# A change to a kernel

A Trainium2 kernel in raw Bass. Each change is traced through the code before it is run; then its result is given, and at the end why.

## The inputs

From the reference program:

~~~python
D_MODEL = 1024
BATCH = 1
SEQ = 512
DEPTH = 2
N_MIXERS = 2
N_POOL_LAYERS = (DEPTH + 1) // 2
N_SSM_LAYERS = DEPTH // 2
RMS_EPS = 1e-5
POOL_WINDOWS = (2, 4, 8, 16)
N_POOL_GROUPS = len(POOL_WINDOWS)
POOL_GROUP = D_MODEL // N_POOL_GROUPS
SSM_EXPAND = 2
D_INNER = SSM_EXPAND * D_MODEL
HEAD_DIM = 64
N_HEADS = D_INNER // HEAD_DIM
N_GROUPS = 4
HEADS_PER_GROUP = N_HEADS // N_GROUPS
D_STATE = 128
CONV_K = 4
CHUNK = 128
CONV_DIM = D_INNER + 2 * N_GROUPS * D_STATE
IN_PROJ_DIM = D_INNER + CONV_DIM + N_HEADS
D_FF = 4 * D_MODEL
kernel_name = "pool_ssd_interleaved_hybrid"
_drawn_inputs = setup_inputs
def setup_inputs(seed: int = 0) -> dict:
    key = jax.random.key(seed)
    ks = jax.random.split(key, 20)
    f32 = jnp.float32
    nrm = lambda k, shape, scale: jax.random.normal(k, shape, f32) * scale
    x = jax.random.normal(ks[0], (BATCH, SEQ, D_MODEL), f32)
    norm_mix_g = 1.0 + nrm(ks[1], (DEPTH, D_MODEL), 0.05)
    norm_mlp_g = 1.0 + nrm(ks[2], (DEPTH, D_MODEL), 0.05)
    pool_w = nrm(ks[3], (N_POOL_LAYERS, N_POOL_GROUPS, POOL_GROUP, POOL_GROUP), POOL_GROUP ** -0.5)
    pool_b = nrm(ks[4], (N_POOL_LAYERS, D_MODEL), 0.02)
    pool_scale = 0.5 + nrm(ks[5], (N_POOL_LAYERS, D_MODEL), 0.05)
    ssm_w_in = nrm(ks[6], (N_SSM_LAYERS, D_MODEL, IN_PROJ_DIM), D_MODEL ** -0.5)
    ssm_conv_w = nrm(ks[7], (N_SSM_LAYERS, CONV_K, CONV_DIM), CONV_K ** -0.5)
    ssm_conv_b = nrm(ks[8], (N_SSM_LAYERS, CONV_DIM), 0.02)
    dt0 = jnp.exp(jax.random.uniform(ks[9], (N_SSM_LAYERS, N_HEADS), f32)
                  * (math.log(0.1) - math.log(0.001)) + math.log(0.001))
    ssm_dt_bias = dt0 + jnp.log(-jnp.expm1(-dt0))
    ssm_a_log = jnp.log(jax.random.uniform(ks[10], (N_SSM_LAYERS, N_HEADS), f32, 1.0, 16.0))
    ssm_d = 1.0 + nrm(ks[11], (N_SSM_LAYERS, N_HEADS), 0.1)
    ssm_norm_g = 1.0 + nrm(ks[12], (N_SSM_LAYERS, D_INNER), 0.05)
    ssm_w_out = nrm(ks[13], (N_SSM_LAYERS, D_INNER, D_MODEL), D_INNER ** -0.5)
    mlp_w1 = nrm(ks[14], (DEPTH, D_MODEL, D_FF), D_MODEL ** -0.5)
    mlp_w2 = nrm(ks[15], (DEPTH, D_FF, D_MODEL), D_FF ** -0.5)
    final_g = 1.0 + nrm(ks[16], (D_MODEL,), 0.05)
    return {"x": x, "norm_mix_g": norm_mix_g, "norm_mlp_g": norm_mlp_g,
            "pool_w": pool_w, "pool_b": pool_b, "pool_scale": pool_scale,
            "ssm_w_in": ssm_w_in, "ssm_conv_w": ssm_conv_w, "ssm_conv_b": ssm_conv_b,
            "ssm_dt_bias": ssm_dt_bias, "ssm_a_log": ssm_a_log, "ssm_d": ssm_d,
            "ssm_norm_g": ssm_norm_g, "ssm_w_out": ssm_w_out,
            "mlp_w1": mlp_w1, "mlp_w2": mlp_w2, "final_g": final_g}
def setup_inputs(seed=0):
    import zlib
    import numpy as np
    out = dict(_drawn_inputs(seed))
    spreads = {}
    factors = {'pool_b': 4.522, 'ssm_conv_b': 3.929}
    for name, (base, spread) in spreads.items():
        noise = np.random.default_rng([zlib.crc32(name.encode()), seed]).standard_normal(out[name].shape)
        drawn = base * np.exp(spread * noise) if base else spread * noise
        out[name] = __import__('jax').numpy.asarray(drawn.astype(out[name].dtype))
    for name, factor in factors.items():
        out[name] = (out[name] * factor).astype(out[name].dtype)
    return out
~~~

## The kernel

This version passes the check below. Parts that the changes do not touch are left out, as marked.

~~~python
from contextlib import ExitStack
import concourse.bass as bass
from concourse import mybir
from concourse.alu_op_type import AluOpType as ALU
F32 = mybir.dt.float32
F32R = mybir.dt.float32r
BF16 = mybir.dt.bfloat16
ACT = mybir.ActivationFunctionType
P = 128
TOK = 512
D_MODEL = 1024
KD = D_MODEL // P
# ... lines 13 to 15 left out
HEADS, HD, GROUPS, CHUNKS, CONV_K = 32, 64, 4, 4, 4
HPG = HEADS // GROUPS
GT = HPG * HD // P
D_INNER = HEADS * HD
# ... lines 20 to 24 left out
BLK = 16
# ... lines 26 to 39 left out
                  ("dt_bias", 32), ("a_log", 32)):
    COLS[_name] = _at
    _at += _n
N_PARAMS = _at
# ... lines 44 to 49 stand in the diff
T_STAT_END, T_NORM_END = 12, 15
T_OUT = GT + 8
HALF = TOK // 2
FIRST, SECOND = slice(0, HALF), slice(HALF, TOK)
# ... lines 54 to 65 left out
def slots(g):
    return PER_GROUP if g < GROUPS - 1 else GT + 16
def half_acc(t):
    return slot_of(GROUPS - 1, T_OUT) + 2 * (t - T_OUT)
def build(nc, xt, x_tok, pooling, weights, dt_weights, params, consts, out_first, out_second):
    ctx = ExitStack()
    with ctx:
        sem = lambda name: ctx.enter_context(nc.semaphore(name))
        at = [nc.sbuf_base + 63 & ~63]
        def sb(name, shape, dtype=F32, offset=None):
            size = 4
            for n in shape[1:]:
                size *= n
            where = at[0] if offset is None else offset
            if offset is None:
                at[0] += size + 31 & ~31
            t = nc.alloc_sbuf_tensor_at(name, shape, dtype, offset=where)
            return t, where
        h, _ = sb("residual", [P, KD, TOK])
# ... lines 85 to 87 left out
        hg, _ = sb("scaled_residual", [P, KD, TOK], F32, o_xlo)
        rows, _ = sb("output_rows", [P, CHUNKS, D_MODEL], F32, o_xhi)
# ... lines 90 to 92 left out
        yx, _ = sb("y_accumulated", [P, BLK, TOK], F32, o_lo)
        zs, _ = sb("z_silu", [P, BLK, TOK], F32, o_hi)
        xn, _ = sb("x_token", [P, CHUNKS, D_MODEL], F32, o_hi)
        junk, _ = sb("x_token_squares", [P, D_MODEL], F32, o_lo)
        pools, _ = sb("pooling_matrices", [P, 2, len(WINDOWS), P + REACH], F32, o_lo + 4 * D_MODEL)
        o_zeros = o_lo + 4 * D_MODEL + 8 * len(WINDOWS) * (P + REACH)
        zeros, _ = sb("zeros", [P, TOK], BF16, o_zeros)
        pooled_by, _ = sb("pooling_normed", [P, CHUNKS, len(WINDOWS), P + REACH], F32, o_zeros + 2 * TOK)
        raw, _ = sb("w_raw", [P, 2, 1024])
        whi, _ = sb("w_hi", [P, 2, 1024], F32R)
        whi_f = whi[:, :, :].bitcast(F32)
        wlo, _ = sb("w_lo", [P, 2, 1024], F32R)
        prm, _ = sb("params", [P, N_PARAMS])
        cst, _ = sb("constants", [P, 3 * P + HEADS])
        ones, upper, ident = (cst[:, i * P:(i + 1) * P] for i in range(3))
        gather4 = cst[:, 3 * P:]
        r_tok, _ = sb("rstd_token", [P, CHUNKS])
        bias, _ = sb("pool_bias", [P, KD])
        tmp, _ = sb("tmp", [P, 2, TOK])
        sq, o_sq = sb("squares", [P, GT, TOK])
        ssq, _ = sb("square_sum", [P, TOK])
        rstd, _ = sb("rstd", [P, TOK])
        bf, _ = sb("b_feature", [P, TOK])
        cf, _ = sb("c_feature", [P, 2, TOK])
        xact, _ = sb("x_conv", [P, GT, TOK])
        xdt, _ = sb("x_dt", [P, CHUNKS, TOK])
        bt, _ = sb("b_token", [P, CHUNKS, P])
        cbm, _ = sb("cb_masked", [P, CHUNKS, P])
        dec, _ = sb("x_dt_decayed", [P, 2, TOK])
        mbuf, _ = sb("m", [P, 2, HPG * P])
        e2, _ = sb("decay_in", [P, 2, GT, P])
# ... lines 124 to 135 stand in the diff
        adt, _ = sb("a_dt", hd4)
# ... lines 137 to 144 stand in the diff
        acs_f, _ = sb("a_cs_feature", [HEADS, TOK], F32, o_sq)
        eacs_f, _ = sb("exp_a_cs_feature", [HEADS, TOK], F32, o_sq + TOK * 4)
        mean_rest, _ = sb("mean_square_of_first_tiles", [P, CHUNKS])
        total_first = sq[:, 2, FIRST]
        rstd_half = sq[:, 3, FIRST]
        assert at[0] <= nc.sbuf_usable_end, (at[0], nc.sbuf_usable_end)
        acs_dram = nc.dram_tensor("acs_scratch", [GROUPS, CHUNKS, HPG, P], F32).ap()
        x_dram = nc.dram_tensor("x_scratch", [GROUPS, CHUNKS * (P // Q), Q, P // Q, GT * Q], F32).ap()
        eacs_dram = nc.dram_tensor("eacs_scratch", [GROUPS, CHUNKS, HPG, P], F32).ap()
        bank = [ctx.enter_context(nc.psum_tensor(f"bank{i}", [P, TOK], F32)) for i in range(8)]
        acc = bank[0:2]
        acc3 = bank[0:3]
        b_misc, b_yd, b_yo, b_st, b_stat = bank[3], bank[4], bank[5], bank[6], bank[7]
# ... lines 158 to 212 left out
        decays = sem("decays_ready")
# ... lines 214 to 219 left out
        xdt_ready = sem("x_dt_ready")
        cbm_ready = sem("cb_ready")
        bt_ready = sem("b_token_ready")
        dec_ready = sem("dec_ready")
# ... lines 224 to 230 left out
        st_ready = sem("state_ready")
# ... lines 232 to 234 left out
        h_step = sem("state_step")
        state_ready = sem("state_updated")
# ... lines 237 to 270 left out
        stat_of = [None, 0, 1, 6, 7]
        SSM_ADD, SSM_STAT = 18, 2
        def lo_source(c, half, r=0):
# ... lines 274 to 279 stand in the diff
        block = ctx.enter_context(nc.Block())
        @block.sync
        def _(sp):
            def load_weights(c, r=0):
                if c >= 2:
                    sp.wait_ge(*lo_source(c - 2, 1, r))
                sp.dma_start(raw[:, c % 2, :], weights[bass.ds(c + r, 1), :, :].rearrange("a p n -> (a p) n")
                             ).then_inc(raw_landed[c % 2], 16)
            def load_acs(g, c):
                if g or c > 1:
                    sp.wait_ge(yd_ready, 4 * g + c - 1)
                sp.dma_start(mbuf[:, c % 2, :],
                             acs_dram[g:g + 1, c, :, :].rearrange("g h t -> g (h t)")
                             .to_broadcast([P, HPG * P])).then_inc(m_landed[c % 2], 16)
            def load_exp_acs(g, c):
                if g or c == 3:
                    sp.wait_ge(y_dec, 3 * g + {1: 0, 2: -1, 3: 1}[c])
                heads = eacs_dram[g:g + 1, c, :, :].rearrange("g (i two) t -> g two i t", two=2)
                for half in range(2):
                    sp.dma_start(e2[64 * half:64 * half + 64, c % 2, :, :],
                                 heads[:, half, :, :].to_broadcast([64, GT, P])).then_inc(e_landed[c % 2], 16)
            def write_blocks(g):
                sp.wait_ge(xt_blocks, g + 1)
                blocks = x_blocks(g)
                for a in range(P // Q):
                    sp.dma_start(x_dram[g, :, :, a, :].rearrange("n q f -> q n f"),
                                 blocks[Q * a:Q * a + Q, :, :]).then_inc(xt_written, 16)
            def read_tokens(g):
                sp.wait_ge(xt_written, 16 * (P // Q) * (g + 1))
                sp.dma_start(yx[:, GT * g:GT * g + GT, :],
                             x_dram[g].rearrange("(c b) q a f -> (b q) c (a f)", c=CHUNKS)
                             ).then_inc(xt_landed, 16)
            for c in range(CHUNKS):
                sp.dma_start(xn[:, c, :], x_tok[c, :, :]).then_inc(xtok_landed[c], 16)
            load_weights(0)
            for m in range(KD):
                if m == 2:
                    load_weights(1)
                sp.dma_start(h[:, m, :], xt[m, :, :]).then_inc(x_landed[m], 16)
            sp.dma_start(cst[:, :], consts).then_inc(consts_landed, 16)
            sp.dma_start(wdt[:, :, :], dt_weights).then_inc(wdt_landed, 16)
            with sp.Fori(0, (U_SSM + 2) // 2) as i:
# ... lines 322 to 324 left out
                if u + 4 < SLOTS + 2:
                    load_weights(U_SSM + u + 4)
            for u in range(5):
# ... lines 328 to 334 stand in the diff
                                 src[g * HPG:(g + 1) * HPG, :].rearrange("h (c t) -> h c t", c=CHUNKS)
                                 ).then_inc(scratch, 16)
            load_ahead(5)
            read_tokens(0)
            sp.wait_ge(scratch, 2 * GROUPS * 16)
# ... lines 340 to 343 left out
            for g in range(GROUPS):
                chunk_after = CHUNK_AFTER
                for t in range(slots(g)):
                    load_ahead(slot_of(g, t))
                    c = chunk_after.get(t)
                    if c in (0, 1):
                        load_acs(g, c + 2)
                    elif c in (2, 3) and g + 1 < GROUPS:
                        load_acs(g + 1, c - 2)
                    c = chunk_after.get(t - 1)
                    if c == 1:
                        load_exp_acs(g, 3)
                    elif c == 2 and g + 1 < GROUPS:
# ... lines 357 to 359 left out
                    if t == 8 and g + 1 < GROUPS:
                        write_blocks(g + 1)
                    if t == 9 and g + 1 < GROUPS:
                        read_tokens(g + 1)
            with sp.Fori(0, (UNITS - U_MLP1 - 2) // 2) as i:
                load_weights(U_MLP1 + 2, 2 * i)
                load_weights(U_MLP1 + 3, 2 * i)
            for what in STORES:
                if len(what) == 2:
                    m = what[0]
                    if m in VECTOR_TILES:
                        sp.wait_ge(out_vector, VECTOR_TILES.index(m) + 2)
                    else:
                        sp.wait_ge(out_pool, POOL_TILES.index(m) + 2)
                    sp.dma_start(out_first[m // 2].rearrange("a p t -> p a t"), hg[:, m:m + 2, FIRST]
                                 ).then_inc(out_written, 16)
                else:
                    c, half = what[:2]
                    if (c, half) in BY_SCALAR:
                        sp.wait_ge(rows_scalar, BY_SCALAR.index((c, half)) + 1)
                    else:
                        sp.wait_ge(rows_vector, BY_VECTOR.index((c, half)) + 1)
                    part = slice(TOK * half, TOK * half + TOK)
                    sp.dma_start(out_second[c - 2, :, part], rows[:, c, part]).then_inc(out_written, 16)
            sp.wait_ge(out_written, 16 * len(STORES))
        @block.scalar
        def _(act):
            act.dma_start(pools[:, 0, :, :], pooling[:, 0, :, :]).then_inc(pools_landed[0], 16)
            def round_half(c, half, r=0):
# ... lines 389 to 394 left out
                part = slice(512 * half, 512 * half + 512)
# ... lines 396 to 501 left out
            for u in range(CONVS):
                ahead(u, 0)
                ahead(u, 1)
                if u == 0:
                    root(1, rstd[:, :])
# ... lines 507 to 514 stand in the diff
                    silu_x(0)
                first_tap(u)
                if u == 1:
                    act.wait_ge(dt_na, 1)
                    act.activation(ex[:, :, :], neg_abs[:, :, :], ACT.Exp).then_inc(dt_exp, 1)
# ... lines 520 to 525 left out
            def skip(g):
                act.wait_ge(xdt_ready, 4 * g + 4)
                for i in range(GT):
                    act.activation(yx[:, GT * g + i, :], xact[:, i, :], ACT.Copy,
# ... lines 530 to 534 left out
            def b_token(g):
                act.wait_ge(bt_mm, g + 1)
                act.activation(bt[:, :, :], b_misc[:, :].rearrange("p (c n) -> p c n", c=CHUNKS),
                               ACT.Copy).then_inc(bt_ready, 1)
            def exp_segments(g, c):
                act.wait_ge(m_landed[c % 2], 16 * (c // 2 + 1) + 32 * g)
                for h in range(HPG):
                    part = mbuf[:, c % 2, P * h:P * h + P]
                    at_head = HEADS * c + HPG * g + h
# ... lines 544 to 546 left out
                act.activation(mbuf[:, c % 2, :], mbuf[:, c % 2, :], ACT.Exp, scale=-1.0).then_inc(exp_done, 1)
            def group_squares(g):
                for i in range(GT):
                    act.wait_ge(gated, GT * g + i + 1)
                    act.activation(sq[:, i, :], yx[:, GT * g + i, :], ACT.Square).then_inc(ysq_ready, 1)
# ... lines 552 to 554 left out
            def norm_hi(g):
                for i in range(GT):
                    act.wait_ge(yn_ready, GT * g + i + 1)
                    act.activation(act_hi[:, GT * g + i, :], yx[:, GT * g + i, :], ACT.Copy,
                                   scale=col("norm_g", GT * g + i)).then_inc(yhi_ready, 1)
            for g in range(GROUPS):
                ends = g == GROUPS - 1
# ... lines 562 to 621 left out
        def _(pool):
            def split_half(c, half, r=0):
# ... lines 624 to 626 left out
                part = slice(512 * half, 512 * half + 512)
# ... lines 628 to 636 left out
            def add_squares(n, m, slot):
                pool.wait_ge(sq_ready, sq_base[n] + m + 1)
                pool.wait_ge(ssq_added, add_base[n] + m)
                pool.tensor_tensor(ssq[:, :], ssq[:, :], sq[:, slot, :], ALU.add).then_inc(ssq_added, 1)
# ... lines 641 to 645 left out
            for m in range(4, KD):
                pool.wait_ge(x_landed[m], 16)
                pool.wait_ge(mapped_ready, m - 3)
                pool.tensor_tensor(h[:, m, :], h[:, m, :], sq[:, m - 4, :], ALU.add).then_inc(rest_added, 1)
# ... lines 650 to 668 left out
                    down(3, 12)
            mlp(U_MLP0, 1, 2)
            def decayed(g, c):
                pool.wait_ge(xdt_ready, 4 * g + c + 1)
# ... lines 673 to 681 stand in the diff
                for i in range(1, GT):
                    pool.wait_ge(ysq_ready, GT * g + i + 1)
                    if i > 1:
                        pool.wait_ge(ysum, (GT - 1) * g + i - 1)
                    pool.tensor_tensor(ssq[:, :], sq[:, 0, :] if i == 1 else ssq[:, :], sq[:, i, :],
                                       ALU.add).then_inc(ysum, 1)
            def sum_lo(g):
                pool.wait_ge(sum_hi_ready, g + 1)
                pool.tensor_tensor(ssum[:, 1, :], ssq[:, :], ssum[:, 0, :].bitcast(F32), ALU.subtract
# ... lines 691 to 714 stand in the diff
            mlp(U_MLP1, 3, 4)
            pool.wait_ge(ssq_added, add_base[4] + KD - 1)
            pool.wait_ge(half_sq, 1)
            pool.tensor_tensor(total_first, ssq[:, FIRST], sq[:, 1, FIRST], ALU.add).then_inc(total_ready, 1)
            pool.wait_ge(rstd_first, 1)
            for m in POOL_TILES:
# ... lines 721 to 724 left out
                pool.tensor_tensor(hg[:, m, FIRST], hg[:, m, FIRST], rstd_half, ALU.mult).then_inc(out_pool, 1)
        @block.tensor
        def _(pe):
# ... lines 728 to 731 left out
            def unit(c, r, out, hi, lo, tile0, start=True, stop=True, tile_wait=None):
                for k in range(8):
# ... lines 734 to 737 left out
                    w = slice(P * k, P * k + P)
# ... lines 739 to 805 left out
            def half_units(u, a, g):
                for half in range(2):
                    out = ssm_acc(a + half)
                    pe.wait_ge(*lo_source(U_SSM + u, half))
                    for k in range(GT):
                        pe.wait_ge(ylo_ready, GT * g + k + 1)
                        w = slice(P * (GT * half + k), P * (GT * half + k) + P)
# ... lines 813 to 815 left out
            def cumulate():
# ... lines 817 to 820 left out
                for c in range(CHUNKS):
                    last = pe.matmul(b_yd[0:HEADS, P * c:P * c + P], adt[:, c, :], upper, start=True, stop=True)
                last.then_inc(cum_ready, 1)
            def dt_product():
                pe.wait_ge(wdt_ready, 1)
                for k in range(KD):
                    part = slice(HEADS * (k % 4), HEADS * (k % 4) + HEADS)
                    last = pe.matmul(b_yd[part, :], wdt[:, k, :], h[:, k, :], start=k < 4, stop=k >= 4)
                last.then_inc(dt_ready, 1)
            for u in range(CONVS):
# ... lines 831 to 835 left out
                if u == 1:
                    pe.wait_ge(dt_scaled, 1)
                    for c in range(CHUNKS):
                        last = pe.matmul(b_misc[:, HEADS * c:HEADS * c + HEADS], tmp[:, 0, P * c:P * c + P],
# ... lines 840 to 843 left out
            def token_major(g):
                pe.wait_ge(bc_act, 2 * g + 2)
                if g:
                    pe.wait_ge(bt_ready, g)
# ... lines 848 to 856 left out
                for c in range(CHUNKS):
                    last = pe.matmul(b_stat[:, P * c:P * c + P], bf[:, P * c:P * c + P],
                                     c_chunk(g, c), start=True, stop=True)
                last.then_inc(cb_mm, 1)
            def c_chunk(g, c):
                return cf[:, g % 2, P * c:P * c + P]
            def chunk(g, c):
                pe.wait_ge(m_ready, 4 * g + c + 1)
                pe.wait_ge(xdt_ready, 4 * g + c + 1)
                if g == 0 and c == 0:
# ... lines 867 to 891 stand in the diff
                    u = slot_of(g, t)
                    if ends and t >= T_OUT:
                        half_units(u, half_acc(t), 2 + (t - T_OUT) // 4)
# ... lines 895 to 900 left out
                        token_major(g)
                    if t == T_STAT and g:
                        pe.wait_ge(cbm_ready, g + 1)
# ... lines 904 to 909 stand in the diff
            mlp(U_MLP1, A_MLP1, 1, 16, 32, 27)
            pe.wait_ge(acc_drained, A_MLP1 + 45)
            for half in range(2):
                unit(UNITS - 4 + half, 0, acc[1][:, :], act_hi, act_lo, 8 * half, start=half == 0, stop=half == 1)
            def last_unit(half, part, out):
                for k in range(8):
                    c = UNITS - 2 + half
                    pe.wait_ge(*lo_source(c, k // 4))
                    w = slice(P * k, P * k + P)
# ... lines 919 to 953 left out
        def _(dve):
            steps = [0]
            def link(ins):
                steps[0] += 1
                ins.then_inc(chain, 1)
                dve.wait_ge(chain, steps[0])
            def residue(n, m):
                dve.wait_ge(xhi_ready, 8 * (n - 1) + m + 1)
                tile = bass.ds(m, 1)
                dve.scalar_tensor_tensor(out=xlo[:, tile, :], in0=h[:, tile, :], scalar=col(gains[n], m),
                                         in1=xhi_f[:, tile, :], op0=ALU.mult, op1=ALU.subtract
                                         ).then_inc(xlo_ready, 1)
            def mean(k, buf, n):
                dve.wait_ge(stat_ready, k + 1)
                dve.tensor_scalar(buf[:, :], b_stat[:, :], 1.0 / n, EPS, ALU.mult, ALU.add
# ... lines 969 to 976 left out
            for c in range(CHUNKS):
                r = r_tok[:, c:c + 1]
                dve.wait_ge(sum_ready, c + 1)
                dve.tensor_scalar(r, r, 1.0 / D_MODEL, EPS, ALU.mult, ALU.add).then_inc(tok_mean, 1)
                dve.wait_ge(tok_root, c + 1)
                link(dve.reciprocal(r, r))
                if c < 2:
                    dve.wait_ge(pools_landed[c], 16)
                for half in range(2):
                    part = slice(2 * half, 2 * half + 2)
                    dve.tensor_scalar(pooled_by[:, c, part, :], pools[:, min(c, 1), part, :], r, None,
                                      ALU.mult).then_inc(pn_ready, 1)
                if c == 0:
                    dve.wait_ge(params_landed, 16)
                    dve.tensor_tensor(bias[:, :], col("pool_b", 0, KD), col("pool_scale", 0, KD), ALU.mult
# ... lines 992 to 1012 left out
            def mlp(u0, a0, first, hid_base, k, n_next):
                for blk in range(2):
                    with dve.Fori(0, BLK // 2) as i:
                        for e in range(2):
# ... lines 1017 to 1022 left out
                            dve.tensor_tensor(tmp[:, e, :], tmp[:, e, :], tmp[:, e, :], ALU.mult
# ... lines 1024 to 1032 left out
                    with dve.Fori(0, KD // 2 - (n_next is None and blk)) as i:
                        for e in range(2):
# ... lines 1035 to 1037 left out
                            dve.tensor_tensor(tmp[:, e, :], acc[(a - a0 + first) % 2][:, :], rstd[:, :], ALU.mult
                                              ).then_inc(acc_drained, 1)
                            dve.wait_ge(acc_drained, a + 1 + 2 * i)
                            dve.tensor_tensor(h[:, tile, :], h[:, tile, :], tmp[:, e:e + 1, :], ALU.add
# ... lines 1042 to 1045 left out
            dve.tensor_tensor(wdt[:, :, :], wdt[:, :, :],
                              col("g2", 0, KD).unsqueeze(2).to_broadcast([P, KD, HEADS]), ALU.mult
# ... lines 1048 to 1051 left out
            def conv_scale(n):
                p = acc3[conv_slot(n) % 3][:, :]
                unit_done(conv_slot(n))
                dve.tensor_tensor(p, p, rstd[:, :], ALU.mult).then_inc(scaled, 1)
            def conv_taps(n):
                p, out = acc3[conv_slot(n) % 3], conv_out(n)
                dve.wait_ge(tap_ready, n + 1)
                for k in range(CONV_K - 2, -1, -1):
# ... lines 1060 to 1062 left out
                    dve.scalar_tensor_tensor(out=out[:, back:], in0=p[:, 0:TOK - back],
                                             scalar=col("conv_w", 24 * k + n), in1=out[:, back:],
                                             op0=ALU.mult, op1=ALU.add
                                             ).then_inc(acc_drained if k == 0 else conv_step, 1)
            def transpose_blocks(g):
                dve.wait_ge(x_act, g + 1)
                blocks = x_blocks(g)
                for i in range(GT):
                    last = dve.transpose(blocks[:, :, Q * i:Q * i + Q],
                                         xact[:, i, :].rearrange("p (n j) -> p n j", j=Q))
# ... lines 1073 to 1077 left out
            dve.tensor_tensor(tmp[:, 0, :], b_yd[:, :], rstd[:, :], ALU.mult).then_inc(dt_scaled, 1)
# ... lines 1079 to 1084 left out
            dt_bias = col("dt_bias", 0, HEADS).unsqueeze(1).to_broadcast(hd4)
            dt_raw = b_misc[:, 0:CHUNKS * HEADS].rearrange("p (c n) -> p c n", c=CHUNKS)
            link(dve.tensor_tensor(dtx[:, :, :], dt_raw, dt_bias, ALU.add))
            dve.scalar_tensor_tensor(out=neg_abs[:, :, :], in0=dtx[:, :, :], scalar=-1.0, in1=dtx[:, :, :],
                                     op0=ALU.mult, op1=ALU.min).then_inc(dt_na, 1)
            link(dve.tensor_scalar(mx[:, :, :], dtx[:, :, :], 0.0, None, ALU.max))
            dve.wait_ge(dt_exp, 2)
            link(dve.tensor_scalar(rc[:, :, :], ex[:, :, :], 2.0, None, ALU.add))
            link(dve.reciprocal(rc[:, :, :], rc[:, :, :]))
            link(dve.tensor_tensor(ex[:, :, :], ex[:, :, :], rc[:, :, :], ALU.mult))
            link(dve.tensor_tensor(s2[:, :, :], ex[:, :, :], ex[:, :, :], ALU.mult))
            link(dve.tensor_scalar(ser[:, :, :], s2[:, :, :], 1.0 / (2 * N_SOFT + 1), None, ALU.mult))
            for n in range(N_SOFT - 1, 0, -1):
                link(dve.scalar_tensor_tensor(out=ser[:, :, :], in0=ser[:, :, :], scalar=1.0 / (2 * n + 1),
                                              in1=s2[:, :, :], op0=ALU.add, op1=ALU.mult))
            link(dve.scalar_tensor_tensor(out=ser[:, :, :], in0=ser[:, :, :], scalar=1.0, in1=ex[:, :, :],
                                          op0=ALU.add, op1=ALU.mult))
            link(dve.scalar_tensor_tensor(out=dt_t[:, :, :], in0=ser[:, :, :], scalar=2.0, in1=mx[:, :, :],
                                          op0=ALU.mult, op1=ALU.add))
# ... lines 1104 to 1109 stand in the diff
                    dve.tensor_copy(acs, b_stat[:, 0:P])
                    link(dve.tensor_copy(cum[:, 1, :], b_stat[:, P:2 * P]))
                    dve.tensor_tensor(dend[:, :], cum[:, 1, :], acs, ALU.subtract).then_inc(dend_in, 1)
                    dve.tensor_copy(acs_f[:, :], b_yd[0:HEADS, :]).then_inc(acsf_ready, 1)
                conv_scale(u)
                if u == 4:
                    transpose_blocks(0)
# ... lines 1117 to 1124 stand in the diff
                return ap.rearrange("p (i t) -> p i t", i=GT)
            def masked_cb(g):
                dve.wait_ge(cb_mm, g + 1)
                dve.tensor_tensor(cbm[:, :, :], b_stat[:, :].rearrange("p (c t) -> p c t", c=CHUNKS),
                                  upper.unsqueeze(1).to_broadcast([P, CHUNKS, P]), ALU.mult).then_inc(cbm_ready, 1)
            def token_x(g, c):
                dve.wait_ge(xt_landed, 16 * (g + 1))
# ... lines 1132 to 1145 stand in the diff
                m = by_head(mbuf[:, c % 2, :])
                dve.tensor_tensor(m, m, cbm[:, c:c + 1, :].to_broadcast([P, HPG, P]), ALU.mult
# ... lines 1148 to 1155 stand in the diff
                    dve.tensor_tensor(y, y, tiles(b_yd[:, :]), ALU.add).then_inc(y_add, 1)
                    return
                dve.wait_ge(yd_ready, 4 * g + c + 1)
# ... lines 1159 to 1171 stand in the diff
                    dve.wait_ge(y_done, 3 * g + c - 1)
                dve.tensor_tensor(tiles(ytmp[:, :]), tiles(b_yo[:, :]), e2[:, c % 2, :, :], ALU.mult
                                  ).then_inc(y_dec, 1)
# ... lines 1175 to 1180 stand in the diff
                for i in range(GT):
                    y = yx[:, GT * g + i, :]
                    dve.tensor_tensor(y, y, zs[:, GT * g + i, :], ALU.mult).then_inc(gated, 1)
            def group_mean(g):
                dve.wait_ge(stat_ready, SSM_STAT + g + 1)
                dve.tensor_scalar(group_root, b_stat[:, :], GROUPS / D_INNER, EPS, ALU.mult, ALU.add
# ... lines 1187 to 1190 left out
            def norm_y(g):
                dve.wait_ge(group_rstd, g + 1)
                for i in range(GT):
                    y = yx[:, GT * g + i, :]
                    dve.tensor_tensor(y, y, b_stat[:, :], ALU.mult).then_inc(yn_ready, 1)
            def norm_lo(g, i):
                dve.wait_ge(yhi_ready, GT * g + i + 1)
                dve.scalar_tensor_tensor(out=act_lo[:, GT * g + i, :], in0=yx[:, GT * g + i, :],
                                         scalar=col("norm_g", GT * g + i), in1=act_hi_f[:, GT * g + i, :],
                                         op0=ALU.mult, op1=ALU.subtract).then_inc(ylo_ready, 1)
            def gate_in(g, t):
                u = slot_of(g, t)
                unit_done(u)
                dve.tensor_tensor(zs[:, GT * g + t, :], acc3[u % 3][:, :], rstd[:, :], ALU.mult
                                  ).then_inc(acc_drained, 1)
            def add_output(m, a):
                dve.tensor_tensor(h[:, m, :], h[:, m, :], acc3[a % 3][:, :], ALU.add).then_inc(acc_drained, 1)
            def add_half_outputs(t):
                for half in range(2):
                    dve.wait_ge(wt_used, 2 * (U_SSM + slot_of(GROUPS - 1, t)) + half + 1)
# ... lines 1211 to 1218 left out
            for g in range(GROUPS):
                ends = g == GROUPS - 1
                for t in range(slots(g)):
# ... lines 1222 to 1224 left out
                    if t == 1 and g:
                        gate(g - 1)
                    if t == 2:
# ... lines 1228 to 1233 stand in the diff
                        decay_times_cb(g, TIMES_CB_IN[t])
                    if t - 1 in CHUNK_AFTER and (ends or t < PER_GROUP):
                        after_chunk(g, CHUNK_AFTER[t - 1])
# ... lines 1237 to 1277 left out
            dve.tensor_tensor(tmp[:, 0, :], acc[1][:, :], rstd[:, :], ALU.mult).then_inc(acc_drained, 1)
            dve.wait_ge(acc_drained, A_MLP1 + 47)
            dve.tensor_tensor(h[:, m, :], h[:, m, :], tmp[:, 0, :], ALU.add).then_inc(h_done, 1)
            def add_half(half, part, product):
                dve.wait_ge(half_ready, half + 1)
                dve.tensor_tensor(tmp[:, 1, part], product[:, part], rstd[:, part], ALU.mult).then_inc(half_scaled, 1)
                dve.wait_ge(half_scaled, half + 1)
                dve.tensor_tensor(h[:, KD - 1, part], h[:, KD - 1, part], tmp[:, 1, part], ALU.add
                                  ).then_inc(half_added, 1)
            def scale_first(m):
                dve.wait_ge(hg_ready, m + 1)
                dve.tensor_tensor(hg[:, m, FIRST], hg[:, m, FIRST], rstd_half, ALU.mult).then_inc(out_vector, 1)
            def scale_rows(c, half):
                dve.wait_ge(rows_ready, ROWS_ORDER.index((c, half)) + 1)
                dve.tensor_scalar(rows[:, c, TOK * half:TOK * half + TOK], bank[TOKEN_BANK[c, half]][:, :],
                                  r_tok[:, c:c + 1], None, ALU.mult).then_inc(rows_vector, 1)
            add_half(0, FIRST, bank[2])
            dve.wait_ge(sum_ready_first, 1)
            dve.tensor_scalar(rstd_half, bank[3][:, FIRST], 1.0 / D_MODEL, EPS, ALU.mult, ALU.add
# ... lines 1297 to 1302 left out
            dve.tensor_scalar(mean_rest[:, 2:4], b_stat[:, 2:4], 1.0 / D_MODEL, EPS, ALU.mult, ALU.add
# ... lines 1304 to 1308 left out
            dve.scalar_tensor_tensor(out=r_tok[:, 2:4], in0=b_stat[:, 2:4], scalar=1.0 / D_MODEL,
                                     in1=mean_rest[:, 2:4], op0=ALU.mult, op1=ALU.add).then_inc(stat_drained, 1)
# ... lines 1311 to 1376 left out
        before = ((l + P - s < w) / w)[:, :REACH]
# ... lines 1378 to 1392 left out
~~~

## The check

Each version is built for the chip and then run in the instruction-level simulator with its race detector on. The run must end, and the outputs must be finite and agree with the reference within bounds. A version can fail by a data race, a semaphore race, a deadlock, NaN or inf, wrong values, a read of memory that it has not written, or a refusal by the build. The simulator fills memory that was never written with NaN and refuses most reads of bytes that still belong to an earlier tile.

## Change 1, to the kernel above

~~~diff
--- before.py
+++ after.py
@@ -44,6 +44,8 @@
 CHUNK_AFTER = {3: 0, 5: 1, 7: 2, 9: 3}
 FALL_IN = {1: 0, 2: 1, 4: 2, 6: 3}
 TIMES_CB_IN = {4: 1, 6: 2, 8: 3}
+STATE_AFTER = {4: 0, 6: 1, 8: 2}
+CARRY_IN = {5: 0, 7: 1, 9: 2}
 T_TOKEN = 1
 Q = 32
 T_STAT, T_NORM = 4, 7
@@ -124,12 +126,12 @@
         state, _ = sb("state", [P, TOK])
         ytmp, _ = sb("y_tmp", [P, TOK])
         hd4 = [P, CHUNKS, HEADS]
-        dtx, _ = sb("dt_x", hd4)
+        dtx, o_dtx = sb("dt_x", hd4)
         neg_abs, o_na = sb("dt_neg_abs", hd4)
         ex, _ = sb("dt_exp", hd4)
         mx, _ = sb("dt_max", hd4)
         rc, o_rc = sb("dt_rc", hd4)
-        ser, _ = sb("dt_series", hd4)
+        ser, o_ser = sb("dt_series", hd4)
         s2, _ = sb("dt_s2", hd4)
         wdt, _ = sb("dt_weights_sb", [P, KD, HEADS], F32, o_rc)
         dt_t, _ = sb("dt_token", hd4)
@@ -137,8 +139,10 @@
         exp_a, _ = sb("exp_a", [P, HEADS])
         cum, _ = sb("cumulated", [P, 2, CHUNKS * HEADS])
         acs = cum[:, 0, :]
-        dend, _ = sb("decay_to_end", [P, CHUNKS * HEADS])
-        cd, _ = sb("chunk_decay", [P, CHUNKS * HEADS])
+        dend, _ = sb("decay_to_end", [P, CHUNKS * HEADS], F32, o_dtx)
+        dt_piece, _ = sb("dt_token_by_piece", [P, CHUNKS * GROUPS, 2, 2, GT], F32, o_ser)
+        dend_piece, _ = sb("decay_to_end_by_piece", [P, (CHUNKS - 1) * GROUPS, 2, 2, GT])
+        cd_piece, _ = sb("chunk_decay_by_piece", [P, (CHUNKS - 2) * GROUPS, 2, 2, GT])
         ones_r, _ = sb("ones_rounded", [P, P], F32R, o_na)
         ssum, _ = sb("group_sum_parts", [P, 2, TOK], F32R, o_sq)
         group_root = sq[:, GT - 1, :]
@@ -274,6 +278,13 @@
             return lo_ready, 2 * c + half + 1 + 2 * r
         def x_blocks(g):
             return yx[:, GT * g:GT * g + GT, :].rearrange("p i t -> p (i t)").rearrange("p (n f) -> p n f", f=GT * Q)
+        def of_heads(t):
+            return t.rearrange("p (n i h) -> p n h i", i=GT, h=2)
+        def of_pieces(t, c, g):
+            return t[:, GROUPS * c + g, :, :, :].rearrange("p h a i -> p (h a i)").unsqueeze(2).to_broadcast(
+                [P, 2 * 2 * GT, Q])
+        def pieces(ap):
+            return ap.rearrange("p (n j) -> p n j", j=Q)
         def conv_out(n):
             g, q = divmod(n, CONVS)
             return xact[:, q, :] if q < GT else bf[:, :] if q == GT else cf[:, g % 2, :]
@@ -328,7 +339,7 @@
                 load_ahead(u)
             write_blocks(0)
             sp.wait_ge(acsf_ready, 1)
-            sp.wait_ge(decays, 3)
+            sp.wait_ge(decays, 5)
             for g in range(GROUPS):
                 for src, dst in ((acs_f, acs_dram), (eacs_f, eacs_dram)):
                     sp.dma_start(dst[g].rearrange("c h t -> h c t"),
@@ -507,8 +518,10 @@
                     act.activation(exp_a[:, :], col("a_log", 0, HEADS), ACT.Exp).then_inc(dt_exp, 1)
                 if u == 5:
                     act.wait_ge(dend_in, 1)
-                    act.activation(dend[:, :], dend[:, :], ACT.Exp).then_inc(decays, 1)
-                    act.activation(cd[:, :], cum[:, 1, :], ACT.Exp).then_inc(decays, 1)
+                    for a in range(2):
+                        act.activation(dend_piece[:, :, :, a, :], of_heads(dend[:, 0:HEADS * (CHUNKS - 1)]), ACT.Exp).then_inc(decays, 1)
+                        act.activation(cd_piece[:, :, :, a, :], of_heads(cum[:, 1, HEADS:HEADS * (CHUNKS - 1)]),
+                                       ACT.Exp).then_inc(decays, 1)
                     act.wait_ge(acsf_ready, 1)
                     act.activation(eacs_f[:, :], acs_f[:, :], ACT.Exp).then_inc(decays, 1)
                 if u == 4:
@@ -673,9 +686,7 @@
                 if c == 2:
                     pool.wait_ge(st_ready, 3 * g + 1)
                 pool.tensor_tensor(
-                    dec[:, c % 2, :].rearrange("p (h d) -> p h d", h=HPG),
-                    xdt[:, c, :].rearrange("p (h d) -> p h d", h=HPG),
-                    dend[:, HEADS * c + HPG * g:HEADS * c + HPG * g + HPG].unsqueeze(2).to_broadcast([P, HPG, HD]),
+                    pieces(dec[:, c % 2, :]), pieces(xdt[:, c, :]), of_pieces(dend_piece, c, g),
                     ALU.mult).then_inc(dec_ready, 1)
             def group_sum(g):
                 pool.wait_ge(stat_ready, SSM_STAT + g)
@@ -691,24 +702,20 @@
                                    ).then_inc(sum_lo_ready, 1)
             for u in range(CONVS):
                 split_weights(U_SSM + u + 2)
-            pool.wait_ge(decays, 1)
+            pool.wait_ge(decays, 3)
             for g in range(GROUPS):
                 for t in range(slots(g)):
                     u = slot_of(g, t)
                     if t == 2 and g:
                         group_sum(g - 1)
                     split_half(U_SSM + u + 2, 0)
-                    if t == 2:
-                        decayed(g, 0)
+                    if t in (2, 4, 6):
+                        decayed(g, (t - 2) // 2)
                     if t == T_STAT - 1 and g:
                         sum_lo(g - 1)
                     if g == GROUPS - 1 and t == T_STAT_END - 1:
                         sum_lo(g)
                     split_half(U_SSM + u + 2, 1)
-                    if t == 2:
-                        decayed(g, 1)
-                    if CHUNK_AFTER.get(t - 1) == 0:
-                        decayed(g, 2)
                     if g == GROUPS - 1 and t == 10:
                         group_sum(g)
             clear_sum(3)
@@ -867,25 +874,27 @@
                     pe.wait_ge(acsf_ready, 1)
                 else:
                     pe.wait_ge(y_add, 4 * g + c)
+                x_heads = xdt[:, c, :].rearrange("p (h a i j) -> p h i a j", h=2, a=2, j=Q)
                 for hh in range(HPG):
                     last = pe.matmul(b_yd[64 * (hh % 2):64 * (hh % 2) + 64, P * (hh // 2):P * (hh // 2) + P],
-                                     xdt[:, c, HD * hh:HD * hh + HD], mbuf[:, c % 2, P * hh:P * hh + P],
+                                     x_heads[:, hh % 2, hh // 2, :, :], mbuf[:, c % 2, P * hh:P * hh + P],
                                      start=True, stop=True)
                 last.then_inc(yd_ready, 1)
                 if c:
                     pe.wait_ge(state_ready, 3 * g + c)
                     if g or c > 1:
                         pe.wait_ge(y_dec, 3 * g + c - 1)
+                    state_tiles = state[:, :].rearrange("p (b i j) -> p i b j", b=4, j=Q)
                     for i in range(GT):
-                        last = pe.matmul(b_yo[:, P * i:P * i + P], state[:, P * i:P * i + P], c_chunk(g, c),
+                        last = pe.matmul(b_yo[:, P * i:P * i + P], state_tiles[:, i, :, :], c_chunk(g, c),
                                          start=True, stop=True)
                     last.then_inc(yo_ready, 1)
-                if c < CHUNKS - 1:
-                    pe.wait_ge(dec_ready, 3 * g + c + 1)
-                    pe.wait_ge(bt_ready, g + 1)
-                    if g and c == 0:
-                        pe.wait_ge(state_ready, 3 * g)
-                    pe.matmul(b_st[:, :], bt[:, c, :], dec[:, c % 2, :], start=True, stop=True).then_inc(st_ready, 1)
+            def state_product(g, c):
+                pe.wait_ge(dec_ready, 3 * g + c + 1)
+                pe.wait_ge(bt_ready, g + 1)
+                if g and c == 0:
+                    pe.wait_ge(state_ready, 3 * g)
+                pe.matmul(b_st[:, :], bt[:, c, :], dec[:, c % 2, :], start=True, stop=True).then_inc(st_ready, 1)
             for g in range(GROUPS):
                 ends = g == GROUPS - 1
                 for t in range(slots(g)):
@@ -904,6 +913,8 @@
                         group_statistic(g - 1)
                     if t in CHUNK_AFTER:
                         chunk(g, CHUNK_AFTER[t])
+                    if t in STATE_AFTER:
+                        state_product(g, STATE_AFTER[t])
                     if ends and t == T_STAT_END:
                         pe.wait_ge(yn_ready, GT * g)
                         group_statistic(g)
@@ -1104,6 +1115,8 @@
             dve.scalar_tensor_tensor(out=adt[:, :, :], in0=dt_t[:, :, :], scalar=-1.0,
                                      in1=exp_a[:, :].unsqueeze(1).to_broadcast(hd4), op0=ALU.mult, op1=ALU.mult
                                      ).then_inc(adt_ready, 1)
+            for a in range(2):
+                link(dve.tensor_copy(dt_piece[:, :, :, a, :], of_heads(dt_t[:, :, :].rearrange("p c h -> p (c h)"))))
             for u in range(2, CONVS):
                 if u == 5:
                     dve.wait_ge(cum_ready, 1)
@@ -1117,8 +1130,6 @@
                 conv_taps(u)
             def by_head(ap):
                 return ap.rearrange("p (h d) -> p h d", h=HPG)
-            def of_group(t, c, g, n):
-                return t[:, HEADS * c + HPG * g:HEADS * c + HPG * g + HPG].unsqueeze(2).to_broadcast([P, HPG, n])
             def y_chunk(g, c):
                 return yx[:, GT * g:GT * g + GT, P * c:P * c + P]
             def tiles(ap):
@@ -1132,14 +1143,8 @@
                 if g and c == 0:
                     dve.wait_ge(yd_ready, 4 * g)
                     dve.wait_ge(dec_ready, 3 * g)
-                out = xdt[:, c, :].rearrange("p (i h a j) -> p h i a j", h=2, a=2, j=Q)
-                landed = yx[:, GT * g + c, :].rearrange("p (h a i j) -> p h i a j", h=2, a=2, j=Q)
-                dt = dt_t[:, c, HPG * g:HPG * g + HPG].rearrange("p (i h) -> p h i", h=2)
-                for half in range(2):
-                    last = dve.tensor_tensor(out[:, half], landed[:, half],
-                                             dt[:, half].unsqueeze(2).unsqueeze(3).to_broadcast([P, GT, 2, Q]),
-                                             ALU.mult)
-                last.then_inc(xdt_ready, 1)
+                dve.tensor_tensor(pieces(xdt[:, c, :]), pieces(yx[:, GT * g + c, :]), of_pieces(dt_piece, c, g),
+                                  ALU.mult).then_inc(xdt_ready, 1)
             def decay_times_cb(g, c):
                 dve.wait_ge(exp_done, 4 * g + c + 1)
                 dve.wait_ge(cbm_ready, g + 1)
@@ -1148,8 +1153,6 @@
                                   ).then_inc(m_ready, 1)
             def after_chunk(g, c):
                 if c == 0:
-                    dve.wait_ge(st_ready, 3 * g + 1)
-                    dve.tensor_copy(state[:, :], b_st[:, :]).then_inc(state_ready, 1)
                     dve.wait_ge(skip_ready, GT * g + GT)
                     dve.wait_ge(yd_ready, 4 * g + 1)
                     y = y_chunk(g, 0)
@@ -1159,13 +1162,9 @@
                 y = y_chunk(g, c)
                 if c < CHUNKS - 1:
                     dve.wait_ge(yo_ready, 3 * g + c)
-                    dve.tensor_tensor(by_head(state[:, :]), by_head(state[:, :]), of_group(cd, c, g, HD), ALU.mult
+                    dve.tensor_tensor(pieces(state[:, :]), pieces(state[:, :]), of_pieces(cd_piece, c - 1, g), ALU.mult
                                       ).then_inc(h_step, 1)
                 dve.tensor_tensor(y, y, tiles(b_yd[:, :]), ALU.add).then_inc(y_add, 1)
-                if c < CHUNKS - 1:
-                    dve.wait_ge(st_ready, 3 * g + c + 1)
-                    dve.wait_ge(h_step, 2 * g + c)
-                    dve.tensor_tensor(state[:, :], state[:, :], b_st[:, :], ALU.add).then_inc(state_ready, 1)
                 dve.wait_ge(yo_ready, 3 * g + c)
                 dve.wait_ge(e_landed[c % 2], 32 * (2 * g + (c == 3) + 1) if c % 2 else 32 * (g + 1))
                 if g or c > 1:
@@ -1175,6 +1174,13 @@
                 dve.wait_ge(y_add, 4 * g + c + 1)
                 dve.wait_ge(y_dec, 3 * g + c)
                 dve.tensor_tensor(y, y, tiles(ytmp[:, :]), ALU.add).then_inc(y_done, 1)
+            def carry(g, c):
+                dve.wait_ge(st_ready, 3 * g + c + 1)
+                if c == 0:
+                    dve.tensor_copy(state[:, :], b_st[:, :]).then_inc(state_ready, 1)
+                    return
+                dve.wait_ge(h_step, 2 * g + c)
+                dve.tensor_tensor(state[:, :], state[:, :], b_st[:, :], ALU.add).then_inc(state_ready, 1)
             def gate(g):
                 dve.wait_ge(z_act, g + 1)
                 dve.wait_ge(y_done, 3 * g + 3)
@@ -1228,6 +1234,8 @@
                         masked_cb(g)
                         token_x(g, 0)
                         decay_times_cb(g, 0)
+                    if t in CARRY_IN:
+                        carry(g, CARRY_IN[t])
                     if t == T_STAT + 1 and g:
                         invert_group(g - 1)
                     if t == 8:
~~~

### Trace

1. The diff, in order.
 - Tables `STATE_AFTER` {4:0, 6:1, 8:2} and `CARRY_IN` {5:0, 7:1, 9:2} are added.
 - `dend` moves onto `dt_x`, and `dt_piece` is laid at `o_ser`. `cd` goes; `dend_piece` and `cd_piece` are new.
 - Helpers `of_heads`, `of_pieces` and `pieces` are added, and `of_group` goes.
 - SP waits `decays` 5 instead of 3.
 - ACT writes four piece exponentials and then `eacs_f`.
 - Pool `decayed` uses pieces, at t = 2, 4, 6, and waits `decays` 3.
 - PE reads `xdt` and `state` through permuted views, and `state_product` leaves `chunk`.
 - DVE fills `dt_piece`; `token_x` becomes one instruction; the state updates move to `carry`.

2. Aliases. `dt_piece` is 16·2·2·4·4 = 1024 bytes, exactly `ser` + `s2` (512 each, adjacent, with `dt_t` next because `wdt` takes an explicit offset). Does a late reader of `ser` or `s2` remain? The last read of `s2` and the read of `ser` into `dt_t` are both inside `link(...)`, which waits for completion. `wdt` covers `rc` + `ser`. PE reads it in `dt_product`, whose result reaches `dt_scaled` and then the product behind `dt_raw`, all before DVE gets here.
 `dend` over `dtx`: the unlinked reader of `dtx` is the `neg_abs` instruction. It increments `dt_na`, ACT waits on that before the exponential that brings `dt_exp` to 2, and DVE waits `dt_exp` 2. The `mx` read is linked. No late reader is left.

3. Space. Removed: 512 + 512. Added: `dend_piece` 12·16·4 = 768 and `cd_piece` 8·16·4 = 512. Net growth is 256 bytes. The printed small buffers, `bias` up to `mean_rest`, come near 71 KB; with 40 KB of `h` and weight buffers visible, the regions behind `o_xlo`, `o_xhi`, `o_lo`, `o_hi` and `N_PARAMS` are left out. If they are 16, 16, 32 and 32 KiB with about 272 parameters, the sum is 212640 against about 208 KiB, about 200 bytes spare. The Trainium skill's SBUF page gives about 208 KiB usable. The exact total cannot be formed; the remaining risk is the assert on `sbuf_usable_end`.

4. Indices. Head number is 32c + 8g + 2i + h. `of_heads` splits (n i h) with i=4, h=2, so n = 4c+g, which is `GROUPS * c + g`. Shapes: `dt_t` 128 → [P,16,2,4], equal to `dt_piece[:, :, :, a, :]`; `dend[:, 0:96]` → 12 rows for chunks 0..2; `cum[:,1,32:96]` → 8 rows for chunks 1, 2, read as `c - 1` (0, 1). Last trips: `decayed(3,2)` reads row 11 of 12, and `carry`'s partner `of_pieces(cd_piece, 1, 3)` reads row 7 of 8. Each has three free dims at most, partition from dim 0.
 Both values of `a` are written, so no NaN piece is left.

5. Layout. The removed `token_x` read `yx` as (h a i j) and wrote (i h a j); now `xdt` keeps (h a i j), 16 pieces of 32. Piece (h,a,i) is multiplied by dt of head 2i+h, as before. Does PE still pick the right columns? For `hh`=5: h=1, i=2, view [2,32] in order (a,j), so d = 32a+j, 64 columns, into partitions 64..127 of column block 2. Same output. `dec`, `b_st` and `state` follow the (h a i j) order; `state_tiles[:, i]` is (b=2h+a, j), giving row 64h+32a+j, the order `y_chunk` uses. `cd_piece` is in the same order. Values agree. Stationary operands become [P,2,32] and [P,4,32], still 64 and 128 columns; the steps lie along the partition, which the access pattern can carry.

6. `decays`. ACT order gives dend a=0 →1, cd a=0 →2, dend a=1 →3, cd a=1 →4, eacs →5. ACT is strict FIFO per the Trainium skill's PSUM page, so value 3 means both halves of `dend_piece` exist, and Pool's wait covers them. SP's 5 covers `eacs_f`. Is `cd_piece` ordered before DVE reads it? DVE has no `decays` wait. `decay_times_cb(g, c)` waits `exp_done`, an ACT instruction behind `m_landed`, whose loads follow the `scratch` stores after `decays` 5. It runs at t=2 and t=4, before `after_chunk` c=1 at t=6.

7. State recurrence, group 0. PE t=3 chunk 0; PE t=4 `state_product` 0 waits `dec_ready` 1 (Pool t=2) and gives `st_ready` 1. DVE t=5 carry 0 copies, `state_ready` 1. PE t=5 chunk 1 reads state, `yo_ready` 1. DVE t=6 waits it, scales state, `h_step` 1. PE t=6 product 1, `st_ready` 2. DVE t=7 waits `st_ready` 2 and `h_step` 1, adds, `state_ready` 2. PE t=7 chunk 2; DVE t=8 `h_step` 2; PE t=8 product 2; DVE t=9 `st_ready` 3, `state_ready` 3; PE t=9 chunk 3. Recurrence matches the old one. For group 3, carry 2 waits `st_ready` 12 and `h_step` 8, which are exactly reached.

8. Deadlock: does DVE at t ever need a later PE step? Carry at t=5 needs PE t=4; PE chunk at t=5 needs DVE t=5. PE's own unit of t=5 is earlier in its loop body or left out; either way it does not need the carry. Pool t=4 `decayed` 1 waits `xdt_ready` 4g+2, later than its old place at t=2. Pool t=6 `decayed` 2 waits `st_ready` 3g+1 from PE t=4 and holds the weights from the second half of slot 8 on. No cycle found. Slots per group: SP's `t == 9` test for g+1 and the chunk at t=9 need ten slots, so carry 2 runs.

9. Reuse. `b_st`: product 1 overwrites it after chunk 1's wait for `state_ready` 3g+1; product 2 after 3g+2; product 0 of the next group waits 3g explicitly. `state`: carry 0 of group g overwrites after `st_ready` 3g+1, which PE issues after chunk(g−1,3), and matmuls complete in order per the TensorE page. `dec` slot 0 at c=2 is held by `st_ready` 3g+1; at the next group's c=0 by `xdt_ready` 4g+1, issued by DVE after carry(g−1,2) has waited `st_ready` 3g. Slot 1 follows by the same chain one step earlier. `bt`: overwritten after `bt_mm`, which PE issues at t=1 of the next group, after product 2 at t=8.

10. Removed waits: the two `st_ready` waits in `after_chunk` guarded `b_st` and the state, both now in `carry`. The y additions keep `yd_ready`, `skip_ready`, `yo_ready`, `e_landed`.

11. Forecast. The riskiest new access is DVE's read of `cd_piece` with no direct wait; `dve.wait_ge(exp_done, 4 * g + c + 1)` orders it. Small doubts remain on the 256 bytes and left-out uses of removed names. A pass is expected.

Verdict before the run: it passes the check (chance of passing: 83 in 100).

### Result

The version was refused by the build.

~~~text
AssertionError: matmul: the stationary operand (lhsT) lowers to [[2048, 128], [128, 2], [1, 32]], which must be a [K, M] pattern with exactly one free dimension (got 3 dims including the partition dim); slice or rearrange lhsT so its free dims merge (the compiler back end: "RHS AP can only have one free dimension")
  line 1397, in kernel: build(nc, *args, out_first, out_second)
  line 733, in build: @block.tensor
  line 915, in _: chunk(g, CHUNK_AFTER[t])
  line 879, in chunk: last = pe.matmul(b_yd[64 * (hh % 2):64 * (hh % 2) + 64, P * (hh // 2):P * (hh // 2) + P],
~~~

## Trying a fix

The message refuses the `lhsT` of `chunk`: `[[2048, 128], [128, 2], [1, 32]]` is 128 partitions, then two free dims. `x_heads` picks head 2i+h from `xdt` ordered (h a i j), so its 64 columns are two runs of 32, 128 elements apart. They cannot merge into the one free dim that a stationary operand may have. Step 5 of the trace accepted this view, and `state_tiles[:, i, :, :]` has the same fault: [128, 4], [1, 32]. The change set it off by keeping the landed order in `xdt`, `dec` and `state`. A repair must make each stationary slice contiguous. Writing `xdt`, `dec` and `state` as (i h a j) does so, without doubling the matmuls: h and a merge into b, leaving b, i, j, so `token_x` stays one instruction and the piece tables stay.

~~~diff
--- before.py
+++ after.py
@@ -282,8 +282,8 @@
             return t.rearrange("p (n i h) -> p n h i", i=GT, h=2)
         def of_pieces(t, c, g):
-            return t[:, GROUPS * c + g, :, :, :].rearrange("p h a i -> p (h a i)").unsqueeze(2).to_broadcast(
-                [P, 2 * 2 * GT, Q])
+            return t[:, GROUPS * c + g, :, :, :].rearrange("p h a i -> p (h a) i").unsqueeze(3).to_broadcast(
+                [P, 2 * 2, GT, Q])
         def pieces(ap):
-            return ap.rearrange("p (n j) -> p n j", j=Q)
+            return ap.rearrange("p (i b j) -> p b i j", b=4, j=Q)
         def conv_out(n):
             g, q = divmod(n, CONVS)
@@ -875,8 +875,7 @@
                 else:
                     pe.wait_ge(y_add, 4 * g + c)
-                x_heads = xdt[:, c, :].rearrange("p (h a i j) -> p h i a j", h=2, a=2, j=Q)
                 for hh in range(HPG):
                     last = pe.matmul(b_yd[64 * (hh % 2):64 * (hh % 2) + 64, P * (hh // 2):P * (hh // 2) + P],
-                                     x_heads[:, hh % 2, hh // 2, :, :], mbuf[:, c % 2, P * hh:P * hh + P],
+                                     xdt[:, c, HD * hh:HD * hh + HD], mbuf[:, c % 2, P * hh:P * hh + P],
                                      start=True, stop=True)
                 last.then_inc(yd_ready, 1)
@@ -885,7 +884,6 @@
                     if g or c > 1:
                         pe.wait_ge(y_dec, 3 * g + c - 1)
-                    state_tiles = state[:, :].rearrange("p (b i j) -> p i b j", b=4, j=Q)
                     for i in range(GT):
-                        last = pe.matmul(b_yo[:, P * i:P * i + P], state_tiles[:, i, :, :], c_chunk(g, c),
+                        last = pe.matmul(b_yo[:, P * i:P * i + P], state[:, P * i:P * i + P], c_chunk(g, c),
                                          start=True, stop=True)
                     last.then_inc(yo_ready, 1)
@@ -1144,5 +1142,6 @@
                     dve.wait_ge(yd_ready, 4 * g)
                     dve.wait_ge(dec_ready, 3 * g)
-                dve.tensor_tensor(pieces(xdt[:, c, :]), pieces(yx[:, GT * g + c, :]), of_pieces(dt_piece, c, g),
+                landed = yx[:, GT * g + c, :].rearrange("p (b i j) -> p b i j", b=4, j=Q)
+                dve.tensor_tensor(pieces(xdt[:, c, :]), landed, of_pieces(dt_piece, c, g),
                                   ALU.mult).then_inc(xdt_ready, 1)
             def decay_times_cb(g, c):
~~~

Each head is again 64 adjacent columns and each state tile 128, so both stationary operands have one free dim. All elementwise operands have shape [P, 4, 4, 32]: three free dims, as the old `token_x` had on the Vector engine. Pool's `decayed` now has three as well, which no printed Pool line shows. No semaphore count or space changes, and the build had already passed the space assert. The Vector block was not yet built, and no run has tested the moved `carry`, so a second fault could still show. Chance of passing: 86 in 100.

The patched version passed the check.

The run confirms that contiguous stationary slices clear the refusal and that the moved `carry` and the state products pass with them; nothing was run on a chip. The patch cures the fault and adds no wait. It gives up only the flat piece order in `xdt`, `dec` and `state`; the one-instruction `token_x` and the piece tables stay. The two matmul hunks were not tested apart. Two sentences written before the run say too much. A stationary slice need not be contiguous: the message asks for exactly one free dimension, and contiguous slices are one way to have it. The shape [P, 4, 4, 32] is that of the operands built with `pieces`, `landed` and `of_pieces`; `carry` still uses flat [P, 512] views.

## Why change 1 failed

The rule is the build's own, given in the message: a matmul's stationary operand is a [K, M] pattern with exactly one free dimension. With an inner step of 1, as here, two such dims count as one only where the outer step equals the inner run's length, here 32. Before the change `token_x` wrote `xdt` head by head, so the columns that each matmul needs stood together, and `xdt[:, c, HD * hh:HD * hh + HD]` and `state[:, P * i:P * i + P]` picked them as single runs.

On a chip. The build refuses this version, so no program exists and nothing reaches a chip.

The trace in hindsight. Step 5 went wrong: "Stationary operands become [P,2,32] and [P,4,32], still 64 and 128 columns; the steps lie along the partition, which the access pattern can carry". It counted columns and checked which value lands where, then took for the stationary operand what the SBUF page says of compute operands in general, that later dims are element steps. It never asked whether (a, j) merges into one free dim. The printed rearrange shows that it does not. Every printed stationary slice in the old kernel is one run; the change replaced two of them with split views.

Step 3's net growth of 256 bytes follows from the printed lines; its figure for the bytes spare rests on supposed sizes of left-out regions, as the step itself says. Step 11 put its doubt on those bytes, on `cd_piece` and on left-out uses of removed names, not on the new matmul operands.

To carry over. When a change permutes a buffer's layout and compensates in a matmul's stationary operand, write that operand as [step, count] pairs and check that its free dims merge into one, besides checking that the right elements are picked.
